# A change to a kernel

A Trainium2 kernel in raw Bass. Each change is traced through the code before it is run; then its result is given, and at the end why.

## The inputs

From the reference program:

~~~python
D_MODEL = 1024
BATCH = 1
SEQ = 512
DEPTH = 2
MEM_LEN = 256
D_FF = 2816
D_CONV = 512
CONV_WIDTH = 31
D_SGU = 512
SGU_GROUPS = 4
SGU_CHUNK = 128
SGU_GROUP_DIM = D_SGU // SGU_GROUPS
NSA_HEADS = 8
NSA_KV_GROUPS = 2
NSA_HEADS_PER_GROUP = NSA_HEADS // NSA_KV_GROUPS
NSA_HEAD_DIM = 64
CMP_LEN = 32
CMP_STRIDE = 16
SEL_BLOCK = 64
TOP_N = 16
WINDOW = 512
Q_BLOCK = 128
X_HEADS = 4
X_HEAD_DIM = 128
N_BRANCHES = 3
NEG_INF = -1e30
FORCE_SCORE = 1e4
EPS = 1e-6
COLS_CONV = 2 * D_CONV
COLS_SGU = 2 * D_SGU
COLS_Q = NSA_HEADS * NSA_HEAD_DIM
COLS_KV = 3 * 2 * NSA_KV_GROUPS * NSA_HEAD_DIM
COLS_NSA_GATE = NSA_HEADS * 3
COLS_MERGE = N_BRANCHES * D_MODEL
IN_COLS = COLS_CONV + COLS_SGU + COLS_Q + COLS_KV + COLS_NSA_GATE + COLS_MERGE
SPLITS = [COLS_CONV,
          COLS_CONV + COLS_SGU,
          COLS_CONV + COLS_SGU + COLS_Q,
          COLS_CONV + COLS_SGU + COLS_Q + COLS_KV,
          COLS_CONV + COLS_SGU + COLS_Q + COLS_KV + COLS_NSA_GATE]
~~~

The reference program's inputs, by name, type and shape:

~~~text
x: float32 [1, 512, 1024]
mem: float32 [1, 256, 1024]
norm_ffn1: float32 [2, 1024]
ffn1_wi: float32 [2, 1024, 5632]
ffn1_wo: float32 [2, 2816, 1024]
norm_mix: float32 [2, 1024]
w_in: float32 [2, 1024, 6424]
conv_w: float32 [2, 31, 512]
conv_b: float32 [2, 512]
conv_ln_g: float32 [2, 512]
conv_ln_b: float32 [2, 512]
conv_out: float32 [2, 512, 1024]
sgu_norm: float32 [2, 512]
sgu_ws: float32 [2, 4, 128, 128]
sgu_b: float32 [2, 4, 128]
sgu_out: float32 [2, 512, 1024]
nsa_q_norm: float32 [2, 64]
nsa_k_norm: float32 [2, 3, 64]
cmp_pe: float32 [2, 2, 32, 64]
cmp_w1: float32 [2, 2, 2048, 64]
cmp_w2: float32 [2, 2, 64, 64]
nsa_out: float32 [2, 512, 1024]
w_out: float32 [2, 1024, 1024]
norm_xattn: float32 [2, 1024]
mem_norm: float32 [2, 1024]
xq: float32 [2, 1024, 512]
xkv: float32 [2, 1024, 1024]
xq_norm: float32 [2, 128]
xk_norm: float32 [2, 128]
xo: float32 [2, 512, 1024]
norm_ffn2: float32 [2, 1024]
ffn2_wi: float32 [2, 1024, 5632]
ffn2_wo: float32 [2, 2816, 1024]
~~~

## The kernel

This version passes the check below. Parts that the changes do not touch are left out, as marked.

~~~python
from contextlib import ExitStack
import concourse.bass as bass
from concourse import mybir
F32 = mybir.dt.float32
F32R = mybir.dt.float32r
BF16 = mybir.dt.bfloat16
ALU = mybir.AluOpType
ACT = mybir.ActivationFunctionType
AX_X = mybir.AxisListType.X
P = 128
EPS = 1e-6
NEG = -1e30
def trunk(nc, x, mem, norm_ffn1, ffn1_wi, ffn1_wo, norm_mix, w_in, conv_w, conv_b, conv_ln_g,
# ... lines 14 to 16 left out
    _, T, D = x.shape
    L = norm_ffn1.shape[0]
    M = mem.shape[1]
    F = ffn1_wo.shape[1]
    CONV_W, DC = conv_w.shape[1:]
    GROUPS, CHUNK = sgu_b.shape[1:]
    DS = sgu_norm.shape[1]
    DH = nsa_q_norm.shape[1]
    XDH = xq_norm.shape[1]
    CMP_LEN = cmp_pe.shape[2]
    HEADS = nsa_out.shape[1] // DH
    KVG = 2
# ... lines 29 to 32 left out
    KD = D // P
    KB = DC // P
    TT = T // P
# ... lines 36 to 40 left out
    PAIRS = HEADS // KVG
# ... lines 42 to 47 left out
    U_CONV = U_KV + 6
    U_SGU = U_CONV + 6
    U_QP = U_SGU + 8
# ... lines 51 to 60 stand in the diff
    ctx = ExitStack()
    with ctx:
        def sb(name, shape, dt=F32):
            return ctx.enter_context(nc.sbuf_tensor(name, shape, dt))
        raw = sb("raw", [P, 2, KD, P])
        wH = sb("wH", [P, 4, KD, P], F32R)
        wL = sb("wL", [P, 4, KD, P], F32R)
        xT = sb("xT", [P, KD, T])
        gxH = sb("gxH", [P, KD, T], F32R)
        gxL = sb("gxL", [P, KD, T], F32R)
        hH = sb("hH", [P, 8, T], F32R)
        hL = sb("hL", [P, 8, T], F32R)
        big = sb("big", [P, 8 * T])
        convb = sb("convb", [P, 4 * (T + CONV_W - 1) + 4 * T])
        qT = sb("qT", [P, 4, T])
        kT = sb("kT", [P, 2, T])
        VW = DH + 1
        vtok = sb("vtok", [P, 4, 4 * VW])
        prob = sb("prob", [P, 6 * T])
        pc = sb("pc", [P, 2, KVG, TT, 32])
# ... lines 81 to 89 stand in the diff
        sq = sb("sq", [P, 2, T])
        tb = sb("tb", [P, 2, T])
        tab = sb("tab", [P, T])
        wsT = sb("wsT", [P, 4, P])
        wsn = sb("wsn", [P, 4, P])
        bbc = sb("bbc", [P, 4, P])
        ident = sb("ident", [P, P])
        ones = sb("ones", [P, P])
# ... lines 98 to 101 left out
        eps = sb("eps", [P, 1])
        w2 = sb("w2", [P, 2, DH])
# ... lines 104 to 117 stand in the diff
        NP_ROWS = 126
        NPAR = NP_ROWS + 4 * CONV_W
# ... lines 120 to 129 left out
        vG = big[:, 4 * T:8 * T].rearrange("p (j t) -> p j t", j=4)
        mrg = big[:, :].rearrange("p (j t) -> p j t", j=8)
# ... lines 132 to 144 stand in the diff
        def xnorm_tile(h, gx, k):
            return (gx if k < 4 else h)[:, k, :]
        ctab = convb[:, 0:4 * P].rearrange("p (a c) -> p a c", a=4)
        G_F1, G_MIX, G_X, G_MEM, G_F2 = 0, 8, 16, 24, 32
        P_CB, P_LG, P_LB, P_SG = 40, 44, 48, 52
        P_XQ, P_XK, P_NQ, P_NK, P_PE, P_CW = 56, 57, 58, 59, 62, NP_ROWS
        def col(c, rows=slice(0, P)):
            return par[rows, c:c + 1]
# ... lines 153 to 159 stand in the diff
        def pair_col(s):
            return s // TT, COLS[s % TT]
        def probs(s):
            w = T if s % 2 == 0 else T // 2
            at = 0 if s % 2 == 0 else 4 * T
# ... lines 165 to 171 left out
        order, seq = [], []
# ... lines 173 to 194 left out
        def gate_unit(n):
            return U_G + (n if n < 2 else 2 * n - 1)
        def branch_unit_of(n):
            return U_G + (2 * n + 2 if n < 23 else 47)
# ... lines 199 to 211 stand in the diff
            return ctx.enter_context(nc.semaphore(name))
        def risen(s, layer, n):
            per_layer, lead = rises[s.name]
            return layer * per_layer + (lead + n)
        landed = [sig(f"landed{i}", 32 * (U // 2)) for i in range(2)]
        split_h = sig("split_h", U)
        split_l = sig("split_l", U, 2)
        unit_mm = sig("unit_mm", U, 4)
        evac = sig("evac", U, 4)
        gx_h = sig("gx_h", 4 * KD)
        gx_l = sig("gx_l", 4 * KD)
# ... lines 223 to 230 stand in the diff
        small = sig("small", 16 * 10)
        memld = sig("memld", 16 * 1)
# ... lines 233 to 275 left out
        mem_sc = sig("mem_sc", 1)
        mem_tr = sig("mem_tr", 4)
        mem_h = sig("mem_h", 4)
# ... lines 279 to 291 stand in the diff
        xk_ok = sig("xk_ok", 2)
# ... lines 293 to 306 left out
        def _(sp):
# ... lines 308 to 330 left out
            def unit(l, u, i, src, kt=KD):
                s = u % 2
                sp.wait_ge(split_l, risen(split_l, l, u - 1 + 4 * i))
                half = kt // 2
                for h in (1, 0):
                    sp.dma_start(raw[:, s, h * half:(h + 1) * half, :], src(h, half))\
                        .then_inc(landed[s], 16)
# ... lines 338 to 373 left out
            with sp.Fori(0, L) as l:
# ... lines 375 to 412 left out
                for n in range(24):
# ... lines 414 to 416 left out
                    else:
                        sp.wait_ge(split_l, risen(split_l, l, u - 1))
# ... lines 419 to 425 left out
                    if n == 18:
# ... lines 427 to 434 stand in the diff
                ffn(l, U_F2, wi2, wo2)
# ... lines 436 to 440 left out
        def _(pool):
# ... lines 442 to 474 left out
            pool.sem_inc(split_l, risen(split_l, 0, 0))
            def low(l, s, i=0):
                n = rows_of(s)
                pool.wait_ge(split_h, risen(split_h, l, s + 1 + 4 * i))
                pool.tensor_tensor(wL[:, s % 4, 0:n, :], raw[:, s % 2, 0:n, :],
                                   wH[:, s % 4, 0:n, :].bitcast(F32), ALU.subtract)\
                                       .then_inc(split_l, 1)
            def lows(l, first, last):
                with pool.Fori(0, (last - first) // 4) as i:
                    for s in range(4):
                        low(l, first + s, i)
            with pool.Fori(0, L) as l:
# ... lines 487 to 493 stand in the diff
                            break
                        w = col(P_CW + CT * CONV_W + k)
                        if k == 0:
                            pool.tensor_scalar(o, cin[:, CT, 0:T], w, col(P_CB + CT), ALU.mult,
                                               ALU.add)
                        else:
                            pool.tensor_scalar(term, cin[:, CT, k:k + T], w, 0.0, ALU.mult,
                                               ALU.add)
                            pool.drain()
                            pool.tensor_tensor(o, o, term, ALU.add)
                        pool.drain()
                        k += 1
# ... lines 506 to 512 stand in the diff
        @block.tensor
        def _(pe):
            mm = pe.matmul
            def unit(l, u, i, kt, rh, rl, n=T, before=None, between=None):
                s = u % 4
                pe.wait_ge(split_l, risen(split_l, l, u + 1 + 4 * i))
                pe.wait_ge(evac, risen(evac, l, u - 3 + 4 * i))
# ... lines 520 to 534 left out
            def stat(l, s, weights, n=T):
                pe.wait_ge(stat_in, risen(stat_in, l, s + 1 if s < 5 else s))
                mm(pO[:, 0:n], weights[:, :], sacc[:, 0:n], start=True, stop=True)\
                    .then_inc(stat_mm, 1)
            gH, gL = (lambda k: gxH[:, k, :]), (lambda k: gxL[:, k, :])
            def norm_ready(l, n):
                def before(k):
                    pe.wait_ge(gx_l, risen(gx_l, l, KD * n + k + 1))
                return before
# ... lines 544 to 565 left out
            def turn(dst, src, k=P):
                return pe.transpose(dst, src, ident[0:k, 0:k])
# ... lines 568 to 583 left out
            with pe.Fori(0, L) as l:
# ... lines 585 to 748 left out
                    def ready(k):
                        if br == "C":
                            pe.wait_ge(c_l, risen(c_l, l, k + 1))
                        else:
                            pe.wait_ge(br_l, risen(br_l, l, (0 if br == "B" else 4) + k + 1))
# ... lines 754 to 789 left out
                def every(step, piece):
                    done = [0]
                    def between():
                        done[0] += 1
                        if done[0] % step == 0:
                            piece(done[0] // step - 1)
                    return between
                between = every(4, opening)
# ... lines 798 to 801 left out
                for i in range(1, NS + 1):
                    between = every(2, lambda p: attention(i, p))
                    branch(i - 1, between)
                    gate(i + 1, between)
                for n in range(NS, 24):
# ... lines 807 to 917 stand in the diff
                    n = 2 * a + hf
                    if n >= 4:
                        pe.wait_ge(fin_cp, n - 3)
                    for k in range(4):
                        last = turn(pg[:, n % 4, k * P:(k + 1) * P],
# ... lines 923 to 925 left out
        def _(act):
            made = [0]
            def copy(o, i, **kw):
                return act.activation(o, i, ACT.Copy, **kw)
            def split(l, u, i=0):
                s, n = u % 2, rows_of(u)
                act.wait_ge(landed[s], risen(landed[s], l, 32 * (u // 2 + 1) + 64 * i))
                act.wait_ge(unit_mm, risen(unit_mm, l, u - 3 + 4 * i))
                copy(wH[:, u % 4, 0:n, :], raw[:, s, 0:n, :]).then_inc(split_h, 1)
            def ahead(l, u, i=0):
                if u + 3 < U:
                    assert made[0] == u + 3
                    made[0] += 1
# ... lines 939 to 945 stand in the diff
                def square(k):
                    act.wait_ge(sq_used, risen(sq_used, l, KD * n + k - 1))
                    act.activation(sq[:, k % 2, :], xT[:, k, :], ACT.Square).then_inc(sq_done, 1)
                if u0 is None:
                    for k in range(KD):
# ... lines 951 to 961 stand in the diff
                for ch, n in enumerate(CH):
                    start = made[0]
                    with act.Fori(0, n // 2) as i:
                        for c in range(2):
                            ahead(l, u + 2 * c, i)
                            act.wait_ge(evac, risen(evac, l, u + 2 * c + 1 + 4 * i))
                            act.activation(sil, tb[:, 0, :], ACT.Silu).then_inc(silu, 1)
                            ahead(l, u + 2 * c + 1, i)
                            act.wait_ge(evac, risen(evac, l, u + 2 * c + 2 + 4 * i))
# ... lines 971 to 981 left out
            with act.Fori(0, L) as l:
# ... lines 983 to 1102 left out
                for i in range(1, NS + 1):
# ... lines 1104 to 1138 left out
                    if i == 7:
# ... lines 1140 to 1144 left out
                        for k in range(KB):
                            copy(hH[:, BR["A"] + k, :], cacc[:, k, :]).then_inc(br_h, 1)
                def merged_high(m):
                    if m == 4:
                        act.wait_ge(unit_mm, risen(unit_mm, l, gate_unit(23) + 1))
                    act.wait_ge(m_in, risen(m_in, l, m + 1))
                    copy(merged_tile(hH, gxH, m), mrg[:, m, :]).then_inc(m_h, 1)
                for m in range(8):
                    if m == 0:
                        pair_high(3)
                    ahead(l, branch_unit_of(NS + m))
                    if NS + 1 + m < 24:
                        merge_gate(NS + 1 + m)
                    if 1 <= m <= 4:
# ... lines 1159 to 1165 stand in the diff
                                           memn[:, a, :], ACT.Square, accum_out=mst[:, a:a + 1])
# ... lines 1167 to 1211 stand in the diff
            TTt, TS, STT = dve.tensor_tensor, dve.tensor_scalar, dve.scalar_tensor_tensor
            def ready(l, u, i=0):
                dve.wait_ge(unit_mm, risen(unit_mm, l, u + 1 + 4 * i))
                return pg[:, u % 4, :]
            def scaled(dst, l, u, by=None):
                bank = ready(l, u)
                return TTt(dst, bank, rstd[:, :] if by is None else by, ALU.mult).then_inc(evac, 1)
# ... lines 1219 to 1225 stand in the diff
                def low(k):
                    dve.wait_ge(gx_h, risen(gx_h, l, KD * n + k + 1))
                    STT(dL(k), xT[:, k, :], col(gain + k), dH(k).bitcast(F32),
                        ALU.mult, ALU.subtract).then_inc(gx_l, 1)
                def add(k):
# ... lines 1231 to 1233 left out
                    if k == 0:
                        dve.tensor_copy(sacc[:, :], sq[:, 0, :]).then_inc(sq_used, 1)
                    else:
                        TTt(sacc[:, :], sacc[:, :], sq[:, k % 2, :], ALU.add).then_inc(sq_used, 1)
# ... lines 1238 to 1257 left out
            def residual(l, u, by):
                def update(k):
                    bank = ready(l, u + k)
                    STT(xT[:, k, :], bank, by, xT[:, k, :], ALU.mult, ALU.add).then_inc(evac, 1)
                return update
# ... lines 1263 to 1289 left out
            for k in range(KD):
                dve.wait_ge(pro_tr, k + 1)
                dve.tensor_copy(xT[:, k, :], pg[:, k % 4, :]).then_inc(pro_cp, 1)
            dve.wait_ge(pro_tr, KD + 1)
            for l in range(L):
                dve.tensor_copy(pall[:, l, 0:NP_ROWS], pT[:, l * P:l * P + NP_ROWS])
# ... lines 1296 to 1307 stand in the diff
                               float(DH) ** -0.5 / slope[j + 4 * e])
            dve.drain().then_inc(evac, risen(evac, 0, 0))
            dve.sem_inc(sq_used, risen(sq_used, 0, 0))
            with dve.Fori(0, L) as l:
                dve.tensor_copy(par[:, :], pall[:, bass.ds(l, 1), :]
# ... lines 1313 to 1319 stand in the diff
                root_of(l, 1, rstd)
                scaled(kvc[:, 0, :], l, U_KV)
                scaled(kvc[:, 1, :], l, U_KV + 1)
# ... lines 1323 to 1332 left out
                def squares(src, n=T):
                    dve.drain()
                    TTt(sacc[:, 0:n], src, src, ALU.mult)
                    stat_given(None)
                def normed(l, s, x_, g, n=T):
                    root_of(l, s, rv, n)
                    return STT(x_, x_, g, rv[:, 0:n], ALU.mult, ALU.mult)
# ... lines 1340 to 1599 left out
                def merged_low(m):
                    dve.wait_ge(m_h, risen(m_h, l, m + 1))
                    TTt(merged_tile(hL, gxL, m), mrg[:, m, :],
                        merged_tile(hH, gxH, m).bitcast(F32), ALU.subtract).then_inc(m_l, 1)
                def memory_low(i):
                    bank = pA[:, i, :]
                    dve.wait_ge(mem_h, risen(mem_h, l, i + 1))
                    for k in range(2):
                        kk = 2 * i + k
                        last = STT(memL[:, kk, :], bank[:, k * M:(k + 1) * M], col(G_MEM + kk),
                                   memH[:, kk, :].bitcast(F32), ALU.mult, ALU.subtract)
                    last.then_inc(mem_l, 1)
                pair_low(3)
                for m in range(8):
                    if NS + 1 + m < 24:
                        gate(NS + 1 + m)
                    branch(NS + m)
# ... lines 1617 to 1692 stand in the diff
                a, hf = divmod(n, 2)
                dve.wait_ge(fin_tr, n + 1)
                dve.tensor_copy(xnat[:, a, hf * T:(hf + 1) * T], pg[:, n % 4, :])\
# ... lines 1696 to 1717 left out
~~~

## The check

Each version is built for the chip and then run in the instruction-level simulator with its race detector on. The run must end, and the outputs must be finite and agree with the reference within bounds. A version can fail by a data race, a semaphore race, a deadlock, NaN or inf, wrong values, a read of memory that it has not written, or a refusal by the build. The simulator fills memory that was never written with NaN and refuses most reads of bytes that still belong to an earlier tile.

## Change 1, to the kernel above

~~~diff
--- before.py
+++ after.py
@@ -51,10 +51,10 @@
     U_NG = U_QP + 4
     U_CONV2 = U_NG + 2
     U_G = U_CONV2 + 2
-    U_WO = U_G + 48
+    U_XKV = U_G + 48
+    U_WO = U_XKV + 8
     U_XQ = U_WO + 8
-    U_XKV = U_XQ + 4
-    U_XO = U_XKV + 8
+    U_XO = U_XQ + 4
     U_F2 = U_XO + 8
     U = U_F2 + FFN
     assert U % 4 == 0
@@ -81,9 +81,11 @@
         att = prob[:, 0:4 * T].rearrange("p (a b t) -> p a b t", a=2, b=2)
         kvc = att[:, 1, :, :]
         tmp3 = sb("tmp3", [P, 3, T])
-        nmx = sb("nmx", [P, TT, 3 * HEADS])
-        nmHL = sb("nmHL", [P, T], F32R)
-        nmH, nmL = nmHL[0:3 * HEADS, :], nmHL[32:32 + 3 * HEADS, :]
+        xnm = sb("xnm", [P, 4, TT])
+        xvar = sb("xvar", [P, TT])
+        xsc = sb("xsc", [P, 4, TT])
+        xb = sb("xb", [P, 4, TT])
+        xden = sb("xden", [P, 2, TT])
         rstd = sb("rstd", [P, T])
         rv = sb("rv", [P, T])
         sacc = sb("sacc", [P, T])
@@ -104,14 +106,12 @@
         hc = sb("hc", [P, 2, 32])
         kcn = sb("kcn", [P, P])
         vcs = sb("vcs", [32, KVG, VW])
-        identR = sb("identR", [P, 3 * HEADS], F32R)
         gates = sb("gates", [P, TT, 3 * HEADS])
         nb = sb("nb", [P, 2, 2, KVG])
         dn = sb("dn", [P, 2, 2, KVG])
         wv = sb("wv", [P, 2, 2, KVG])
         nbc = sb("nbc", [P, KVG, TT])
         wc = sb("wc", [P, KVG, TT])
-        ow = sb("ow", [P, 2, 6])
         g8 = sb("g8", [P, PAIRS + 1])
         islope = sb("islope", [P, PAIRS])
         mst = sb("mst", [P, 2])
@@ -132,13 +132,14 @@
         xnat = big[:, :].rearrange("p (a d) -> p a d", a=TT)
         sil, sr, hb = tmp3[:, 0, :], tmp3[:, 1, :], tmp3[:, 2, :]
         memn = att[:, :, :, :].rearrange("p a b t -> p (a b t)").rearrange("p (a d) -> p a d", a=2)
-        memH = hH[:, 0:4, :].rearrange("p a t -> p (a t)").rearrange("p (k m) -> p k m", k=KD)
-        memL = hL[:, 0:4, :].rearrange("p a t -> p (a t)").rearrange("p (k m) -> p k m", k=KD)
+        memH = gxH[:, 0:4, :].rearrange("p a t -> p (a t)").rearrange("p (k m) -> p k m", k=KD)
+        memL = gxL[:, 0:4, :].rearrange("p a t -> p (a t)").rearrange("p (k m) -> p k m", k=KD)
         kx = kT[:, :, :].rearrange("p a t -> p (a t)").rearrange("p (h m) -> p h m", h=4)
-        vx = vtok[:, :, :].rearrange("p a b -> p (a b)")[:, 0:8 * (XDH + 1)]\
+        vx = vtok[:, :, :].rearrange("p a b -> p (a b)")[:, 0:8 * XDH]\
             .rearrange("p (a h c) -> p a h c", a=2, h=4)
+        xP = prob[:, 0:4 * T].rearrange("p (i c m) -> p i c m", i=2, c=TT)
+        xpt = prob[:, 4 * T:6 * T].rearrange("p (a t) -> p a t", a=2)
         vt = vtok[:, :, :].rearrange("p a (g c) -> p a g c", g=4)
-        o8 = wsT
         pt = sq
         def merged_tile(h, gx, k):
             return (h if k < 4 else gx)[:, k, :]
@@ -153,7 +154,7 @@
         pg = ctx.enter_context(nc.psum_tensor("pg", [P, 4, T], F32))
         pA = ctx.enter_context(nc.psum_tensor("pA", [P, 4, T], F32))
         pS, pT, pO = pA[:, 0:2, :], pA[:, 2, :], pA[:, 3, :]
-        NSTAT = 20
+        NSTAT = 16
         COLS = (3, 0, 2, 1)
         NS = PAIRS * TT
         RING = 2
@@ -199,13 +200,14 @@
         def rows_of(u):
             if U_NG <= u < U_CONV2 or U_XO <= u < U_F2:
                 return 4
-            if U_G <= u < U_WO and u in [branch_unit_of(n) for n in range(24)]:
+            if U_G <= u < U_XKV and u in [branch_unit_of(n) for n in range(24)]:
                 return 4
             return KD
-        order = ["nm"]
-        for h in range(4):
-            order += [(h, 0), (h, 1)] + ([("turn", h - 2)] if h >= 2 else [])
-        XSTEP = {key: n for n, key in enumerate(order + [("turn", 2), ("turn", 3)])}
+        XSTEP = {key: n for n, key in enumerate(
+            [("z", 0), ("z", 1), (0, 0), (0, 1), ("z", 2), (1, 0), (1, 1), ("z", 3),
+             (2, 0), (2, 1), (3, 0), (3, 1)])}
+        def mm_index(n):
+            return n if n < 10 else {12: 10, 13: 11, 15: 12}[n]
         rises = {}
         def sig(name, per_layer, lead=0):
             rises[name] = (per_layer, lead)
@@ -223,8 +225,8 @@
         sq_done = sig("sq_done", 4 * KD)
         sq_used = sig("sq_used", 4 * KD, 2)
         stat_in = sig("stat_in", NSTAT - 1)
-        stat_mm = sig("stat_mm", NSTAT - 2)
-        stat_rt = sig("stat_rt", NSTAT - 2)
+        stat_mm = sig("stat_mm", 13)
+        stat_rt = sig("stat_rt", 13)
         silu = sig("silu", 2 * FT)
         hid_h = sig("hid_h", 2 * FT)
         hid_l = sig("hid_l", 2 * FT)
@@ -279,13 +281,16 @@
         mem_l = sig("mem_l", 4)
         xv_tr = sig("xv_tr", 2)
         xv_cp = sig("xv_cp", 2)
-        xs_mm = sig("xs_mm", 8)
-        xs_out = sig("xs_out", 8)
-        xnm_l = sig("xnm_l", 1)
+        x_sq = sig("x_sq", 4)
+        xs_mm = sig("xs_mm", 4)
         xst_mm = sig("xst_mm", len(XSTEP))
         xst_out = sig("xst_out", len(XSTEP))
+        x_rt = sig("x_rt", 4)
+        x_b = sig("x_b", 4)
+        x_exp = sig("x_exp", 4)
+        x_p = sig("x_p", 4)
         xpv = sig("xpv", 4)
-        xo_out = sig("xo_out", 4)
+        xo_h = sig("xo_h", 4)
         xo_l = sig("xo_l", 4)
         par_in = sig("par_in", 1)
         q_ok = sig("q_ok", PAIRS)
@@ -427,8 +432,8 @@
                         sp.wait_ge(st_mm, risen(st_mm, l, NSTEP))
                         sp.dma_start(memn, mem[0].rearrange("(a p) d -> p a d", p=P))\
                             .then_inc(memld, 16)
-                for u0, w, n, kt in ((U_WO, w_out[l], 8, KD), (U_XQ, xq[l], 4, KD),
-                                     (U_XKV, xkv[l], 8, KD), (U_XO, xo[l], 8, 4)):
+                for u0, w, n, kt in ((U_XKV, xkv[l], 8, KD), (U_WO, w_out[l], 8, KD),
+                                     (U_XQ, xq[l], 4, KD), (U_XO, xo[l], 8, 4)):
                     with sp.Fori(0, n // 4) as i:
                         for c in range(4):
                             unit(l, u0 + c, i, at_col(w, i * (4 * P) + c * P), kt)
@@ -487,7 +492,7 @@
                 lows(l, 0, U_SGU)
                 pool.wait_ge(cin_in, risen(cin_in, l, 1))
                 k, o, term = 0, cacc[:, CT, :], wsn[:, :, :].rearrange("p g t -> p (g t)")
-                for u in range(U_SGU, U_WO):
+                for u in range(U_SGU, U_XKV):
                     low(l, u)
                     for _ in range(1 if u < U_CONV2 else 2):
                         if k == CONV_W:
@@ -506,7 +511,7 @@
                         if k == CONV_W:
                             pool.drain().then_inc(conv_in, 1)
                 assert k == CONV_W
-                lows(l, U_WO, U_XO)
+                lows(l, U_XKV, U_XO)
                 for u in range(U_XO, U_F2):
                     low(l, u)
                 lows(l, U_F2, U)
@@ -807,111 +812,132 @@
                     branch(n)
                     if n + 2 < 24:
                         gate(n + 2)
+                    if n == 21:
+                        pe.wait_ge(mem_sc, risen(mem_sc, l, 1))
+                        for i in range(4):
+                            for k in range(2):
+                                for a in range(2):
+                                    at = (2 * k + a) * P
+                                    kk = 2 * i + k
+                                    last = turn(pA[:, i, at:at + P],
+                                                memn[:, a, kk * P:(kk + 1) * P])
+                            last.then_inc(mem_tr, 1)
+                def mem_ready(k):
+                    pe.wait_ge(mem_l, risen(mem_l, l, k // 2 + 1))
+                def xv_turned(i):
+                    pe.wait_ge(evac, risen(evac, l, U_XKV + 6 + 2 * i))
+                    if i == 1:
+                        pe.wait_ge(xv_cp, risen(xv_cp, l, 1))
+                    for a in range(2):
+                        for hh in range(2):
+                            last = turn(pT[:, (2 * a + hh) * P:(2 * a + hh + 1) * P],
+                                        tb[:, i, hh * M + a * P:hh * M + (a + 1) * P])
+                    last.then_inc(xv_tr, 1)
+                for h in range(8):
+                    unit(l, U_XKV + h, 0, KD, lambda k: memH[:, k, :], lambda k: memL[:, k, :], n=M,
+                         before=mem_ready if h == 0 else None)
+                    if h == 3:
+                        stat(l, 12, ones)
+                    if h == 6:
+                        xv_turned(0)
+                    if h == 7:
+                        stat(l, 13, ones)
                 def m_ready(k):
                     pe.wait_ge(m_l, risen(m_l, l, k + 1))
                 for m in range(8):
                     unit(l, U_WO + m, 0, KD, lambda k: merged_tile(hH, gxH, k),
                          lambda k: merged_tile(hL, gxL, k), before=m_ready if m == 0 else None)
-                pe.wait_ge(mem_sc, risen(mem_sc, l, 1))
-                for i in range(4):
-                    for k in range(2):
-                        for a in range(2):
-                            at = (2 * k + a) * P
-                            kk = 2 * i + k
-                            last = turn(pA[:, i, at:at + P], memn[:, a, kk * P:(kk + 1) * P])
-                    last.then_inc(mem_tr, 1)
+                    if m == 0:
+                        xv_turned(1)
+                def x_bank(key):
+                    n = XSTEP[key]
+                    if n:
+                        pe.wait_ge(xst_out, risen(xst_out, l, n))
+                    else:
+                        pe.wait_ge(xv_cp, risen(xv_cp, l, 2))
+                    return pT
+                def x_norms(h):
+                    bank = x_bank(("z", h))
+                    if h == 0:
+                        pe.wait_ge(stat_in, risen(stat_in, l, 14))
+                        for c in range(TT):
+                            mm(bank[:, c:c + 1], sacc[:, c * P:(c + 1) * P], ones[:, 0:1],
+                               start=True, stop=True)
+                    pe.wait_ge(x_sq, risen(x_sq, l, h + 1))
+                    for c in range(TT):
+                        last = mm(bank[:, 4 + c:5 + c], sq[:, h % 2, c * P:(c + 1) * P],
+                                  ones[:, 0:1], start=True, stop=True)
+                    last.then_inc(xst_mm, 1)
+                def x_scores(h):
+                    if h:
+                        pe.wait_ge(x_exp, risen(x_exp, l, h))
+                    else:
+                        pe.wait_ge(xk_ok, risen(xk_ok, l, 2))
+                    pe.wait_ge(evac, risen(evac, l, U_XQ + h + 1))
+                    for c in range(TT):
+                        last = mm(pS[:, c // 2, c % 2 * M:(c % 2 + 1) * M],
+                                  qT[:, h, c * P:(c + 1) * P], kx[:, h, :], start=True, stop=True)
+                    last.then_inc(xs_mm, 1)
+                def x_turned(h, a):
+                    bank = x_bank((h, a))
+                    pe.wait_ge(x_p, risen(x_p, l, h + 1))
+                    for c in range(TT):
+                        last = turn(bank[:, c * P:(c + 1) * P],
+                                    xP[:, h % 2, c, a * P:(a + 1) * P])
+                    last.then_inc(xst_mm, 1)
+                def x_values(h):
+                    if h:
+                        pe.wait_ge(xo_l, risen(xo_l, l, h))
+                    for a in range(2):
+                        pe.wait_ge(xst_out, risen(xst_out, l, XSTEP[h, a] + 1))
+                        last = mm(pO, vx[:, a, h, :], xpt[:, a, :], start=(a == 0), stop=(a == 1))
+                    last.then_inc(xpv, 1)
+                def beside_queries(j, p):
+                    if j >= 1:
+                        if p == 2:
+                            x_norms(j - 1)
+                        if p == 3:
+                            x_scores(j - 1)
+                    if j >= 2:
+                        if p == 4:
+                            x_turned(j - 2, 0)
+                        if p == 5:
+                            x_turned(j - 2, 1)
+                        if p == 7:
+                            x_values(j - 2)
                 for j in range(4):
                     unit(l, U_XQ + j, 0, KD, lambda k: xnorm_tile(hH, gxH, k),
                          lambda k: xnorm_tile(hL, gxL, k),
-                         before=norm_ready(l, 2) if j == 0 else None)
-                    if j == 1:
-                        pe.wait_ge(mem_l, risen(mem_l, l, 4))
-                    if j >= 1:
-                        stat(l, 11 + j, ones)
-                def x_scores(h):
-                    for half in range(2):
-                        n = 2 * h + half
-                        if n >= 2:
-                            pe.wait_ge(xs_out, risen(xs_out, l, n - 1))
-                        for c in range(2):
-                            at = (2 * half + c) * P
-                            last = mm(pS[:, half, c * M:(c + 1) * M], qT[:, h, at:at + P],
-                                      kx[:, h, :], start=True, stop=True)
-                        last.then_inc(xs_mm, 1)
-                def mem_ready(k):
-                    pe.wait_ge(mem_l, risen(mem_l, l, k // 2 + 1))
-                XSTAT = {1: 15, 2: 16, 3: 17, 5: 18}
-                for h in range(8):
-                    unit(l, U_XKV + h, 0, KD, lambda k: memH[:, k, :], lambda k: memL[:, k, :], n=M,
-                         before=mem_ready if h == 0 else None)
-                    if h in XSTAT:
-                        stat(l, XSTAT[h], ones)
-                    if h >= 6:
-                        i = h - 6
-                        pe.wait_ge(xk_ok, risen(xk_ok, l, i + 1))
-                        if i == 0:
-                            pe.wait_ge(mem_l, risen(mem_l, l, 4))
-                        x_scores(2 * i)
-                        x_scores(2 * i + 1)
-                        pe.wait_ge(evac, risen(evac, l, U_XKV + 6 + 2 * i))
-                        if i == 1:
-                            pe.wait_ge(xv_cp, risen(xv_cp, l, 1))
-                        for a in range(2):
-                            for hh in range(2):
-                                last = turn(pT[:, (2 * a + hh) * P:(2 * a + hh + 1) * P],
-                                            tb[:, i, hh * M + a * P:hh * M + (a + 1) * P])
-                        last.then_inc(xv_tr, 1)
-                def all_of(c, m):
-                    one = identR[:, c:c + 1]
-                    return bass.AP(tensor=one.tensor, offset=one.offset, ap=[one.ap[0], [0, m]])
-                def x_free(key):
-                    n = XSTEP[key]
-                    if n >= 2:
-                        pe.wait_ge(xst_out, risen(xst_out, l, n - 1))
-                    return pA[:, n % 2, :]
-                def x_values(h):
-                    pe.wait_ge(xst_out, risen(xst_out, l, XSTEP[h, 1] + 1))
-                    if h >= 1:
-                        pe.wait_ge(xo_out, risen(xo_out, l, h))
-                    for c in range(TT):
-                        at = c % 2 * (XDH + 1)
-                        for a in range(2):
-                            p0 = (h % 2 * 2 + a) * T + c * P
-                            last = mm(pA[:, 2 + c // 2, at:at + XDH + 1], prob[:, p0:p0 + P],
-                                      vx[:, a, h, :], start=(a == 0), stop=(a == 1))
-                    last.then_inc(xpv, 1)
-                def x_turned(h):
-                    pe.wait_ge(xo_out, risen(xo_out, l, h + 1))
-                    bank = x_free(("turn", h))
-                    for c in range(TT):
-                        last = turn(bank[:, c * P:(c + 1) * P], o8[:, c, :])
-                    last.then_inc(xst_mm, 1)
-                pe.wait_ge(xs_out, risen(xs_out, l, 8))
-                bank = x_free("nm")
-                for c in range(TT):
-                    last = turn(bank[0:3 * HEADS, c * P:(c + 1) * P], nmx[:, c, :])
-                last.then_inc(xst_mm, 1)
-                pe.wait_ge(xv_cp, risen(xv_cp, l, 2))
-                pe.wait_ge(xnm_l, risen(xnm_l, l, 1))
-                for h in range(4):
-                    for a in range(2):
-                        bank = x_free((h, a))
-                        mm(bank, all_of(h, P), nmHL[:, :], start=True, stop=False)
-                        mm(bank, kx[:, h, a * P:(a + 1) * P], qT[:, h, :], start=False,
-                           stop=True).then_inc(xst_mm, 1)
-                    if h >= 2:
-                        x_turned(h - 2)
-                    if h >= 1:
-                        x_values(h - 1)
-                x_turned(2)
+                         before=norm_ready(l, 2) if j == 0 else None,
+                         between=every(3, lambda p: beside_queries(j, p)))
+                def xo_part(k):
+                    pe.wait_ge(xo_l, risen(xo_l, l, k + 1))
+                    for m in range(4):
+                        s = (U_XO + m) % 4
+                        if k == 0:
+                            pe.wait_ge(split_l, risen(split_l, l, U_XO + m + 1))
+                            pe.wait_ge(evac, risen(evac, l, U_XO + m - 3))
+                        mm(pg[:, s, :], wH[:, s, k, :], hH[:, k, :], start=(k == 0), stop=False)
+                        mm(pg[:, s, :], wH[:, s, k, :], hL[:, k, :], start=False, stop=False)
+                        last = mm(pg[:, s, :], wL[:, s, k, :], hH[:, k, :], start=False,
+                                  stop=(k == 3))
+                        if k == 3:
+                            last.then_inc(unit_mm, 1)
+                x_norms(3)
+                x_scores(3)
+                xo_part(0)
+                x_turned(2, 0)
+                x_turned(2, 1)
+                xo_part(1)
+                x_values(2)
+                x_turned(3, 0)
+                x_turned(3, 1)
+                xo_part(2)
                 x_values(3)
-                x_turned(3)
-                def xo_ready(k):
-                    pe.wait_ge(xo_l, risen(xo_l, l, k + 1))
-                for m in range(8):
-                    unit(l, U_XO + m, 0, 4, lambda k: hH[:, k, :], lambda k: hL[:, k, :],
-                         before=xo_ready if m == 0 else None)
-                ffn(l, U_F2, 1, 3, 19)
+                xo_part(3)
+                for m in range(4, 8):
+                    unit(l, U_XO + m, 0, 4, lambda k: hH[:, k, :], lambda k: hL[:, k, :])
+                ffn(l, U_F2, 1, 3, 15)
             pe.wait_ge(evac, risen(evac, L, 0))
             for a in range(TT):
                 for hf in range(2):
@@ -939,7 +965,7 @@
                     split(l, u + 3, i)
             def gx_tile(k):
                 return gxH[:, k, :]
-            def norm(l, n, gain, dst, u0):
+            def norm(l, n, gain, dst, u0, given=0):
                 def high(k):
                     act.wait_ge(evac, risen(evac, l, 0 if u0 is None else u0 + k + 1))
                     copy(dst(k), xT[:, k, :], scale=col(gain + k)).then_inc(gx_h, 1)
@@ -951,11 +977,12 @@
                         high(k)
                 for k in range(KD):
                     if u0 is not None:
-                        ahead(l, u0 + k)
+                        if k >= given:
+                            ahead(l, u0 + k)
                         high(k)
                     square(k)
             def root(l, s, dst, scale, n=T):
-                act.wait_ge(stat_mm, risen(stat_mm, l, s + 1 if s < 10 else s - 1))
+                act.wait_ge(stat_mm, risen(stat_mm, l, mm_index(s) + 1))
                 act.activation(dst[:, 0:n], pO[:, 0:n], ACT.Sqrt, bias=eps[:, 0:1],
                                scale=scale).then_inc(stat_rt, 1)
             def ffn(l, u, last_norm):
@@ -1159,7 +1186,7 @@
                         merged_high(m - 1)
                     if NS + 2 + m < 24:
                         ahead(l, gate_unit(NS + 2 + m))
-                    if m == 5:
+                    if m == 3:
                         act.wait_ge(memld, risen(memld, l, 16))
                         for a in range(2):
                             act.activation(sq[:, :, :].rearrange("p a t -> p (a t)"),
@@ -1167,45 +1194,83 @@
                             act.drain()
                         act.activation(mst[:, :], mst[:, :], ACT.Sqrt, bias=eps[:, 0:1],
                                        scale=1.0 / D).then_inc(mem_st, 1)
-                for m in range(4, 8):
+                    if m == 6:
+                        act.wait_ge(unit_mm, risen(unit_mm, l, gate_unit(23) + 1))
+                        for i in range(4):
+                            act.wait_ge(mem_tr, risen(mem_tr, l, i + 1))
+                            for k in range(2):
+                                kk = 2 * i + k
+                                last = copy(memH[:, kk, :], pA[:, i, k * M:(k + 1) * M],
+                                            scale=col(G_MEM + kk))
+                            last.then_inc(mem_h, 1)
+                for m in range(4, 6):
                     merged_high(m)
-                norm(l, 2, G_X, lambda k: xnorm_tile(hH, gxH, k), U_WO)
-                for i in range(4):
-                    act.wait_ge(mem_tr, risen(mem_tr, l, i + 1))
-                    for k in range(2):
-                        kk = 2 * i + k
-                        last = copy(memH[:, kk, :], pA[:, i, k * M:(k + 1) * M],
-                                    scale=col(G_MEM + kk))
-                    last.then_inc(mem_h, 1)
-                for j in range(4):
-                    ahead(l, U_XQ + j)
-                    if j >= 1:
-                        root(l, 11 + j, rstd if j == 1 else rv, 1.0 / (D if j == 1 else XDH))
                 for h in range(8):
                     ahead(l, U_XKV + h)
-                    if h in (1, 2, 3, 5):
-                        root(l, {1: 15, 2: 16, 3: 17, 5: 18}[h], rv, 1.0 / XDH)
-                def x_taken(key):
-                    act.wait_ge(xst_mm, risen(xst_mm, l, XSTEP[key] + 1))
-                    return pA[:, XSTEP[key] % 2, :]
-                def x_out(h):
-                    bank = x_taken(("turn", h))
-                    copy(qT[:, h, :], bank)
-                    copy(hH[:, h, :], bank).then_inc(xst_out, 1)
-                copy(nmH[:, :], x_taken("nm")[0:3 * HEADS, :]).then_inc(xst_out, 1)
-                for h in range(4):
+                    if h == 1:
+                        merged_high(6)
+                        merged_high(7)
+                    if h == 3:
+                        root(l, 12, rv, 1.0 / XDH)
+                    if h == 7:
+                        root(l, 13, rv, 1.0 / XDH)
+                norm(l, 2, G_X, lambda k: xnorm_tile(hH, gxH, k), U_WO)
+                def x_square(h):
+                    act.wait_ge(evac, risen(evac, l, U_XQ + h + 1))
                     if h >= 2:
-                        act.wait_ge(xpv, risen(xpv, l, h - 1))
-                    for a in range(2):
-                        p0 = (h % 2 * 2 + a) * T
-                        act.activation(prob[:, p0:p0 + T], x_taken((h, a)), ACT.Exp)\
-                            .then_inc(xst_out, 1)
+                        act.wait_ge(xst_mm, risen(xst_mm, l, XSTEP["z", h - 2] + 1))
+                    act.activation(sq[:, h % 2, :], qT[:, h, :], ACT.Square).then_inc(x_sq, 1)
+                def x_root(h):
+                    act.wait_ge(xst_out, risen(xst_out, l, XSTEP["z", h] + 1))
+                    act.activation(xsc[:, h, :], xsc[:, h, :], ACT.Sqrt).then_inc(x_rt, 1)
+                def x_exps(h):
+                    act.wait_ge(x_b, risen(x_b, l, h + 1))
                     if h >= 2:
-                        x_out(h - 2)
-                x_out(2)
-                x_out(3)
-                norm(l, 3, G_F2, gx_tile, U_XO)
-                root(l, 19, rstd, 1.0 / D)
+                        act.wait_ge(xst_mm, risen(xst_mm, l, XSTEP[h - 2, 1] + 1))
+                    for c in range(TT):
+                        act.activation(xP[:, h % 2, c, :], pS[:, c // 2, c % 2 * M:(c % 2 + 1) * M],
+                                       ACT.Exp, bias=xb[:, h, c:c + 1], scale=xsc[:, h, c:c + 1],
+                                       accum_out=xden[:, h % 2, c:c + 1])
+                    act.drain().then_inc(x_exp, 1)
+                def x_turned_out(h, a):
+                    act.wait_ge(xst_mm, risen(xst_mm, l, XSTEP[h, a] + 1))
+                    if h:
+                        act.wait_ge(xpv, risen(xpv, l, h))
+                    copy(xpt[:, a, :], pT).then_inc(xst_out, 1)
+                def x_high(h):
+                    act.wait_ge(xpv, risen(xpv, l, h + 1))
+                    copy(hH[:, h, :], pO).then_inc(xo_h, 1)
+                ahead(l, U_XQ)
+                x_square(0)
+                ahead(l, U_XQ + 1)
+                x_root(0)
+                x_square(1)
+                x_exps(0)
+                ahead(l, U_XQ + 2)
+                x_root(1)
+                x_turned_out(0, 0)
+                x_turned_out(0, 1)
+                x_square(2)
+                x_exps(1)
+                x_high(0)
+                ahead(l, U_XQ + 3)
+                x_root(2)
+                x_turned_out(1, 0)
+                x_turned_out(1, 1)
+                x_square(3)
+                ahead(l, U_XO)
+                x_exps(2)
+                x_high(1)
+                x_root(3)
+                x_turned_out(2, 0)
+                x_turned_out(2, 1)
+                x_exps(3)
+                x_high(2)
+                x_turned_out(3, 0)
+                x_turned_out(3, 1)
+                x_high(3)
+                norm(l, 3, G_F2, gx_tile, U_XO, 1)
+                root(l, 15, rstd, 1.0 / D)
                 ffn(l, U_F2, None)
         @block.vector
         def _(dve):
@@ -1219,7 +1284,7 @@
             def stat_given(s):
                 dve.drain().then_inc(stat_in, 1)
             def root_of(l, s, dst, n=T):
-                dve.wait_ge(stat_rt, risen(stat_rt, l, s + 1 if s < 10 else s - 1))
+                dve.wait_ge(stat_rt, risen(stat_rt, l, mm_index(s) + 1))
                 dve.reciprocal(dst[:, 0:n], dst[:, 0:n])
                 dve.drain()
             def norm(l, n, dH, dL, gain, update):
@@ -1296,12 +1361,6 @@
                 dve.tensor_copy(pall[:, l, NP_ROWS:NPAR],
                                 pT[:, (2 + l) * P:(2 + l) * P + 4 * CONV_W])
             dve.wait_ge(consts, 1)
-            dve.memset(nmx[:, :, :], 0.0)
-            dve.tensor_copy(nmHL[:, :], sacc[:, :])
-            dve.tensor_copy(identR[:, :], sacc[:, 0:3 * HEADS])
-            dve.drain()
-            for r in (0, 32):
-                dve.tensor_copy(identR[r:r + 3 * HEADS, :], ident[r:r + 3 * HEADS, r:r + 3 * HEADS])
             for j in range(PAIRS):
                 for e in range(KVG):
                     dve.memset(islope[e * DH:(e + 1) * DH, j:j + 1],
@@ -1313,7 +1372,8 @@
                                 .rearrange("p a c -> p (a c)")).then_inc(par_in, 1)
                 dve.drain()
                 TS(g8[:, 0:PAIRS], islope[:, :], col(P_NQ), None, ALU.mult)
-                TS(g8[:, PAIRS:PAIRS + 1], col(P_XQ), float(XDH) ** -0.5, None, ALU.mult)
+                TS(g8[:, PAIRS:PAIRS + 1], col(P_XQ), col(P_XK), float(XDH) ** -0.5, ALU.mult,
+                   ALU.mult)
                 norm(l, 0, gx_high, gx_low, G_F1, None)
                 root_of(l, 0, rstd)
                 ffn(l, 0, 0, (1, gx_high, gx_low, G_MIX))
@@ -1617,76 +1677,96 @@
                     if m == 4:
                         for k in range(4):
                             merged_low(k)
-                    if m == 6:
+                    if m == 4:
                         dve.wait_ge(mem_st, risen(mem_st, l, 1))
                         dve.reciprocal(mst[:, :], mst[:, :])
                         dve.drain()
                         for a in range(2):
                             last = TS(memn[:, a, :], memn[:, a, :], mst[:, a:a + 1], None, ALU.mult)
                         last.then_inc(mem_sc, 1)
+                for i in range(4):
+                    memory_low(i)
                 for m in range(4, 8):
                     merged_low(m)
-                norm(l, 2, lambda k: xnorm_tile(hH, gxH, k), lambda k: xnorm_tile(hL, gxL, k), G_X,
-                     residual(l, U_WO, 1.0))
-                for i in range(4):
-                    memory_low(i)
-                root_of(l, 12, rstd)
-                for j in range(4):
-                    scaled(qT[:, j, :], l, U_XQ + j)
-                    if j:
-                        normed(l, 12 + j, qT[:, j - 1, :], g8[:, PAIRS:PAIRS + 1])
-                    squares(qT[:, j, :])
-                def x_max(h):
-                    for half in range(2):
-                        dve.wait_ge(xs_mm, risen(xs_mm, l, 2 * h + half + 1))
-                        dve.tensor_reduce(nmx[:, 2 * half:2 * half + 2, h],
-                                          pS[:, half, :].rearrange("p (c m) -> p c m", c=2),
-                                          AX_X, ALU.max, negate=True).then_inc(xs_out, 1)
                 for h in range(8):
                     bank = ready(l, U_XKV + h)
                     dst = kx[:, h, :] if h < 4 else tb[:, (h - 4) // 2,
                                                        ((h - 4) % 2) * M:((h - 4) % 2 + 1) * M]
                     dve.tensor_copy(dst, bank[:, 0:M]).then_inc(evac, 1)
                     if h == 1:
-                        normed(l, 16, qT[:, 3, :], g8[:, PAIRS:PAIRS + 1])
                         squares(kT[:, 0, :])
-                    if h in (3, 5):
-                        normed(l, 17 + (h == 5), kT[:, (h == 5) * 1, :], col(P_XK))
+                    if h == 5:
+                        normed(l, 12, kT[:, 0, :], g8[:, PAIRS:PAIRS + 1])
                         dve.drain().then_inc(xk_ok, 1)
-                    if h == 3:
                         squares(kT[:, 1, :])
-                    if h == 4:
-                        dve.memset(vx[:, :, :, XDH:XDH + 1], 1.0)
-                    if h >= 6:
-                        x_max(2 * (h - 6))
-                        x_max(2 * (h - 6) + 1)
-                        i = h - 6
-                        dve.wait_ge(xv_tr, risen(xv_tr, l, i + 1))
-                        dve.tensor_copy(vx[:, :, 2 * i:2 * i + 2, 0:XDH],
+                    if h == 6:
+                        dve.wait_ge(xv_tr, risen(xv_tr, l, 1))
+                        dve.tensor_copy(vx[:, :, 0:2, :],
                                         pT.rearrange("p (a h c) -> p a h c", a=2, h=2))\
                                             .then_inc(xv_cp, 1)
-                dve.wait_ge(xst_out, risen(xst_out, l, XSTEP["nm"] + 1))
-                TTt(nmL[:, :], pA[0:3 * HEADS, XSTEP["nm"] % 2, :], nmH[:, :].bitcast(F32),
-                    ALU.subtract).then_inc(xnm_l, 1)
+                normed(l, 13, kT[:, 1, :], g8[:, PAIRS:PAIRS + 1])
+                dve.drain().then_inc(xk_ok, 1)
+                dve.wait_ge(xv_tr, risen(xv_tr, l, 2))
+                dve.tensor_copy(vx[:, :, 2:4, :],
+                                pT.rearrange("p (a h c) -> p a h c", a=2, h=2)).then_inc(xv_cp, 1)
+                norm(l, 2, lambda k: xnorm_tile(hH, gxH, k), lambda k: xnorm_tile(hL, gxL, k), G_X,
+                     residual(l, U_WO, 1.0))
+                def x_query(h):
+                    bank = ready(l, U_XQ + h)
+                    dve.tensor_copy(qT[:, h, :], bank).then_inc(evac, 1)
+                def x_mean(h):
+                    dve.wait_ge(xst_mm, risen(xst_mm, l, XSTEP["z", h] + 1))
+                    if h == 0:
+                        TS(xvar[:, :], pT[:, 0:4], 1.0 / D, EPS, ALU.mult, ALU.add)
+                        dve.drain()
+                        TS(xvar[:, :], xvar[:, :], EPS, None, ALU.mult)
+                        dve.drain()
+                    STT(xsc[:, h, :], pT[:, 4:8], 1.0 / XDH, xvar[:, :], ALU.mult, ALU.add)\
+                        .then_inc(xst_out, 1)
+                def x_max(h):
+                    dve.wait_ge(xs_mm, risen(xs_mm, l, h + 1))
+                    for half in range(2):
+                        dve.tensor_reduce(xnm[:, h, 2 * half:2 * half + 2],
+                                          pS[:, half, :].rearrange("p (c m) -> p c m", c=2),
+                                          AX_X, ALU.max, negate=True)
+                    dve.wait_ge(x_rt, risen(x_rt, l, h + 1))
+                    dve.reciprocal(xsc[:, h, :], xsc[:, h, :])
+                    dve.drain()
+                    TTt(xb[:, h, :], xnm[:, h, :], xsc[:, h, :], ALU.mult).then_inc(x_b, 1)
+                def x_weigh(h):
+                    d = xden[:, h % 2, :]
+                    dve.wait_ge(x_exp, risen(x_exp, l, h + 1))
+                    dve.reciprocal(d, d)
+                    dve.drain()
+                    for c in range(TT):
+                        t = xP[:, h % 2, c, :]
+                        last = TS(t, t, d[:, c:c + 1], None, ALU.mult)
+                    last.then_inc(x_p, 1)
                 def x_low(h):
-                    dve.wait_ge(xst_out, risen(xst_out, l, XSTEP["turn", h] + 1))
-                    TTt(hL[:, h, :], qT[:, h, :], hH[:, h, :].bitcast(F32), ALU.subtract)\
-                        .then_inc(xo_l, 1)
-                for h in range(4):
-                    dve.wait_ge(xpv, risen(xpv, l, h + 1))
-                    banks = pA[:, 2:4, 0:2 * (XDH + 1)].rearrange("p a (m c) -> p a m c", m=2)
-                    w = ow[:, :, 0:2]
-                    dve.reciprocal(w, banks[:, :, :, XDH])
-                    dve.drain()
-                    w = bass.AP(tensor=w.tensor, offset=w.offset,
-                                ap=[w.ap[0], [6, 2], [1, 2], [0, XDH]])
-                    TTt(o8[:, :, :].rearrange("p (a m) c -> p a m c", a=2),
-                        banks[:, :, :, 0:XDH], w, ALU.mult).then_inc(xo_out, 1)
-                    if h >= 1:
-                        x_low(h - 1)
+                    dve.wait_ge(xo_h, risen(xo_h, l, h + 1))
+                    TTt(hL[:, h, :], pO, hH[:, h, :].bitcast(F32), ALU.subtract).then_inc(xo_l, 1)
+                x_query(0)
+                x_mean(0)
+                x_max(0)
+                x_query(1)
+                x_weigh(0)
+                x_mean(1)
+                x_max(1)
+                x_query(2)
+                x_weigh(1)
+                x_low(0)
+                x_mean(2)
+                x_max(2)
+                x_query(3)
+                x_weigh(2)
+                x_low(1)
+                x_mean(3)
+                x_max(3)
+                x_weigh(3)
+                x_low(2)
                 x_low(3)
                 norm(l, 3, gx_high, gx_low, G_F2, residual(l, U_XO, 1.0))
-                root_of(l, 19, rstd)
+                root_of(l, 15, rstd)
                 ffn(l, U_F2, 1, None)
                 dve.drain()
             for n in range(2 * TT):
~~~

### Trace

1. Hunks in order.
 - Units become U_G, U_XKV, U_WO, U_XQ, U_XO, and `U` keeps its total. Tiles xnm, xvar, xsc, xb, xden replace nmx, nmHL, identR, ow.
 - `memH`/`memL` move to gxH/gxL tiles 0..3. `vx` loses its ones column. `xP` and `xpt` are views of prob.
 - NSTAT is 16; `XSTEP` has 12 steps, all on pT; semaphores x_sq, x_rt, x_b, x_exp, x_p, xo_h are new.
 - SP and Pool follow the unit order. PE turns memory at n == 21, runs XKV, WO, then XQ with attention pieces between, then `xo_part`.
 - ACT and DVE are reordered to match, and `g8` folds in the key gain.

2. Shapes. The new tiles hold 16+4+16+16+8 = 60 floats against 512 for nmHL alone, so space shrinks. `xP` is 2*4*256 = 2048 = 4T, `xpt` is 2T, and prob is 6T. `vx` needs 8*128 = 1024 of vtok's 1040.

3. Unit stream. Pool: `lows(l, U_XKV, U_XO)` covers 8+8+4 = 20, a multiple of 4; `rows_of` gives KD to XKV, WO and XQ. SP lists XKV, WO, XQ, XO. ACT must satisfy `assert made[0] == u + 3`: the calls run through XKV 0..7, WO 0..7 in norm 2, XQ 0..3, `ahead(l, U_XO)`, then norm 3 with `given=1` starting at XO+1. None is skipped or repeated.

4. Do the memory tiles overwrite live gate operands? The gates read gxH 0..3. ACT waits `gate_unit(23) + 1` on unit_mm before writing memH. DVE writes memL after mem_h, hence later still. Merged tiles 4..7 occupy gxH 4..7, which is disjoint. Norm 2 rewrites gxH 0..3 only after `evac` of a WO unit, behind all XKV matmuls in PE program order. Closed.

5. Can PE stall at n == 21 on mem_sc? With U_G as 0, gate(23) is unit 45, branch(21) is 44 and branch(22) is 46. DVE at m == 4 needs gate(21), branch(20) and m_h 4. ACT supplies m_h 4 at m == 4 and mem_st at m == 3. That mem_st needs memld, issued by SP at n == 18. ACT has by then asked for splits to unit 44, beyond what SP loads before n == 18. So mem_sc arrives without PE passing n == 21. The turns write all pA banks after DVE's in-order `pair_low(3)` and after ACT's `pair_high(3)`, which precedes its mem_st.

6. Could XKV and merged 6,7 wait on each other? DVE runs `memory_low` 0..3, then `merged_low` 4..7, before the first XKV evacuation. ACT issues `merged_high(6)` after `ahead(l, U_XKV + 1)`, whose split of XKV+4 needs unit XKV complete. That unit needs mem_l 4, set before merged_low, and evac up to XKV-4. No cycle.

7. Statistics. stat_in: s = 12, 13, 14, 15 map to the same counts, and 15 = NSTAT-1. stat_mm and stat_rt: 10 earlier, then indices 10, 11, 12, total 13. Stat 12 follows XKV+3 and needs `squares(kT[:, 0, :])` from h == 1. DVE waits for root 12 at h == 5, which ACT runs at h == 3. Stat 13 rewrites pO only after stat_in 13, behind normed(12) and thus ACT's read. rv is protected by the same chain.

8. Value turns. `xv_turned(0)` needs evac XKV+6, given at h == 5; DVE reads at h == 6. `xv_turned(1)` sits after unit WO+0, which needs m_l 8 and evac XKV+5, both before DVE's wait for xv_tr 2. DVE enters norm 2 afterward. Closed.

9. XSTEP against PE order. j=1: z0. j=2: z1, (0,0), (0,1). j=3: z2, (1,0), (1,1). After: z3, (2,0), (2,1), (3,0), (3,1). This is the dictionary order 0..11. Is xst_out ambiguous, with ACT and DVE both incrementing? Step n starts only at xst_out n, so increment n+1 follows increment n; a wait names one increment.

10. First heads, DVE against ACT. x_query(0) gives evac; x_square(0); PE z0; x_mean(0); x_root(0); x_max(0) has xs_mm 1 and x_rt 1. x_query(1) then lets x_square(1) proceed, and x_exps(0) has x_b 1; x_weigh(0) follows x_query(1), so no loop. At j=2, z1 needs x_sq 2 and scores(1) needs x_exp 1. Turned(0,0) needs x_p 1 and xst_out 2; ACT evacuates after x_root(1), whose x_mean(1) precedes. x_values(0) needs xst_out 4, all before x_query(2).

11. Middle and last heads. x_values(1) needs xo_l 1, given by `x_low(0)` before x_mean(2). `ahead(l, U_XO)` needs XQ+3 complete; its pieces need ACT's turned_out(1,1), which comes earlier. After the loop, scores(3) needs x_exp 3; xo_part(0) needs split XO+3 and evac U_XO, the latter from x_query(3). turned(2,0) needs x_p 3 and x_mean(3). ACT x_exps(3) needs x_b 4, then x_high(2) needs xpv 3. turned_out(3,0) needs xpv 3, met. xo_part(3) needs xo_l 4 from x_low(3). The chain ends.

12. Piece p == 7 needs 24 calls of `between` in one KD unit. The loop calling it is left out; three products per tile, as in `xo_part`, give 24 for KD = 8, but the call site is not printed.

13. Reuse. sq slot h%2 waits for XSTEP["z", h-2]; norm 3 squares come after XO evac, hence after x_norms(3). xP waits for the (h-2,1) turn. xpt waits for xpv h. pS is rewritten after x_exp, which follows an ACT drain and DVE's max. pO is rewritten after xo_l, behind both readers. hH 0..3 is last read by WO, before any xpv. xo_part accumulates four groups in four different pg banks, so one start cannot clear another's bits, which the Trainium skill's PSUM page scopes to a bank and its quadrants.

14. Several starts in pT, columns 0..7: each product is complete by itself. That page says a start clears bits, not data, so the earlier columns survive.

15. Arithmetic. xvar = EPS*(mean x² + EPS), and xsc = mean q² + xvar; its inverse root equals rstd times the head norm's inverse root. g8 is xq*xk*XDH^-0.5, applied to kx. exp(xsc*s - xsc*max) is right as xsc > 0. Dividing xP by xden and then transposing gives [m, q], and vx [m, d] gives [d, q] in pO.

16. Same-engine reads: x_max drains between reciprocal and product, x_weigh drains before using d, and x_mean drains xvar twice. The two-input operations have at most one PSUM tensor. Pointer scale, bias and accumulator are ACTIVATE operands.

17. Weighing: no printed line fails. The riskiest new access is memH over gxH 0..3, closed by the wait on `gate_unit(23) + 1`. The remaining doubt is the unprinted `between` count, where a shortfall would hang. The forecast is a pass.

Verdict before the run: it passes the check (chance of passing: 79 in 100).

### Result

The version passed the check. It also gave the right result on a Trainium2 chip.

## Why change 1 passed

A near version deadlocked:

~~~text
DeadlockException: Deadlock detected!
simulate(): machine quiescent with 7 timeline(s) still parked — deadlock:
  Core 0: PE waits for PL, PL waits for ACT, ACT waits for PE.
  The program has branches, so an instruction said to be still to come may never run.
  Core 0: PE is stuck at I-7954 (EventSemaphore, just before kernel.py:920): split_l (Sem103) is 169 and must be >= 170. PL I-2288 (TensorTensor, kernel.py:484) adds 1 on each pass of its loop, and PL is stuck in that loop at I-2741; 83 more instructions would add to it.
[cut]
~~~

From that version to this one:

~~~diff
--- before.py
+++ after.py
@@ -966,5 +966,5 @@
             def gx_tile(k):
                 return gxH[:, k, :]
-            def norm(l, n, gain, dst, u0):
+            def norm(l, n, gain, dst, u0, given=0):
                 def high(k):
                     act.wait_ge(evac, risen(evac, l, 0 if u0 is None else u0 + k + 1))
@@ -978,5 +978,6 @@
                 for k in range(KD):
                     if u0 is not None:
-                        ahead(l, u0 + k)
+                        if k >= given:
+                            ahead(l, u0 + k)
                         high(k)
                     square(k)
@@ -1258,4 +1259,5 @@
                 x_turned_out(1, 1)
                 x_square(3)
+                ahead(l, U_XO)
                 x_exps(2)
                 x_high(1)
@@ -1268,5 +1270,5 @@
                 x_turned_out(3, 1)
                 x_high(3)
-                norm(l, 3, G_F2, gx_tile, U_XO)
+                norm(l, 3, G_F2, gx_tile, U_XO, 1)
                 root(l, 15, rstd, 1.0 / D)
                 ffn(l, U_F2, None)
~~~

The weak spot is the head of the output projection. `xo_part(0)` runs on PE before `x_turned(2, 0)` and waits for the low half of four units: at m == 3, `risen(split_l, l, U_XO + m + 1)` means `U_XO` + 4. Pool makes that half only after ACT splits `U_XO` + 3. The line that keeps it right is `ahead(l, U_XO)` before `x_exps(2)`, since `ahead` splits u + 3. That split needs unit XQ+3 finished, and XQ+3's pieces need only ACT work issued earlier, up to `x_turned_out(1, 1)`.

In the near version this split was the first `ahead` of `norm(l, 3, ...)`, after `x_turned_out(2, 0)`. That copy waits for a PE turn behind `xo_part(0)`. The message shows the ring: PE waits for PL, PL for ACT, ACT for PE, with `split_l` at 169 against 170, one unit short. The wait is likely m == 3: less the lead of 2, 170 asks for 168 units and 167 exist. `given=1` and `if k >= given:` only stop norm 3 from repeating the split, which the `made[0]` assert would refuse. The rule comes from the code: each engine's stream runs in its written order; the message confirms the ring.

The trace in hindsight. The forecast was right. Step 11 decided it: it named "split XO+3" as `xo_part(0)`'s need and showed that `ahead(l, U_XO)` waits for XQ+3, whose pieces rest on earlier ACT work. It did not spell out that this split must precede `x_turned_out(2, 0)`; step 3 confirmed that no split is skipped or doubled. The counts of steps 2, 5, 7, 8 and 9 recompute as written. Step 12 rested on a left-out call site for the 24 calls of `between`; the pass settles it, because `x_values` at p == 7 must run for `xpv` to rise. Step 5 leaned partly on unprinted SP loads and on `pair_low` and `pair_high`; the run ended, so no stall arose there.

To carry over. When matmuls of a later unit are moved up between attention steps, check that the engine preparing that unit's weights issues its split before it waits for any step the tensor engine runs after those matmuls, and that the split's own wait is met by earlier work.
